# A change to a kernel

A Trainium2 kernel in Tile. Each change is traced through the code before it is run; then its result is given, and at the end why.

## The inputs

From the reference program:

~~~python
D_MODEL = 1024
BATCH = 1
SEQ = 256
DEPTH = 2
GRID_W = 64
CTX_LEN = 256
MIX_WIDTH = D_MODEL
N_BRANCH = 3
HEAD_DIM = 128
ATT_HEADS = MIX_WIDTH // HEAD_DIM
ATT_KV_HEADS = ATT_HEADS // 4
ATT_WIDTH = ATT_HEADS * HEAD_DIM
KV_WIDTH = ATT_KV_HEADS * HEAD_DIM
Q_BLOCK = 128
ROPE_THETA = 10000.0
HG_KDIM = 128
HG_HEADS = MIX_WIDTH // HG_KDIM
HG_VDIM = MIX_WIDTH // HG_HEADS
HG_KWIDTH = HG_HEADS * HG_KDIM
HG_VWIDTH = HG_HEADS * HG_VDIM
HG_CHUNK = 64
HG_MIN_F = 1e-6
HY_WIDTH = MIX_WIDTH
HY_ORDER = 2
HY_SHORT = 3
HY_BANDS = 16
HY_EMB = 1 + 2 * HY_BANDS
HY_FILTER_HIDDEN = 64
HY_FAST_DECAY = 0.3
HY_SLOW_DECAY = 1.5
HY_TARGET = 1e-2
HY_MIN_DECAY = math.log(HY_TARGET) / HY_SLOW_DECAY
HY_MAX_DECAY = math.log(HY_TARGET) / HY_FAST_DECAY
D_FF = 4 * D_MODEL
EPS = 1e-6
F32 = jnp.float32
IN_TOTAL = (ATT_WIDTH + 2 * KV_WIDTH + 3 * HG_KWIDTH + 2 * HG_VWIDTH
            + (HY_ORDER + 1) * HY_WIDTH + N_BRANCH * D_MODEL)
_first_inputs = setup_inputs
~~~

The reference program's inputs, by name, type and shape:

~~~text
x: float32 [1, 256, 1024]
c: float32 [1, 1024]
ctx: float32 [1, 256, 1024]
c_ctx: float32 [1024]
ada_w: float32 [2, 1024, 6144]
ada_b: float32 [2, 6144]
norm1_g: float32 [2, 1024]
norm2_g: float32 [2, 1024]
w_in: float32 [2, 1024, 12800]
q_norm_g: float32 [2, 128]
k_norm_g: float32 [2, 128]
hg_lb_raw: float32 [2, 2, 1024]
hg_norm_g: float32 [2, 128]
hy_short_w: float32 [2, 3, 3072]
hy_short_b: float32 [2, 3072]
hy_filt_w1: float32 [2, 33, 64]
hy_filt_b1: float32 [2, 64]
hy_filt_w2: float32 [2, 64, 64]
hy_filt_b2: float32 [2, 64]
hy_filt_w3: float32 [2, 64, 4096]
hy_freq: float32 [2, 2, 64]
hy_bias: float32 [2, 2, 1024]
w_branch: float32 [2, 3, 1024, 1024]
w_out: float32 [2, 1024, 1024]
w_mlp1: float32 [2, 1024, 4096]
w_mlp2: float32 [2, 4096, 1024]
~~~

## The kernel

This version passes the check below. Parts that the changes do not touch are left out, as marked.

~~~python
import heapq
import math
import re
from contextlib import ExitStack, contextmanager
from itertools import chain, islice
from types import SimpleNamespace
import numpy as np
import concourse.bass as bass
import concourse.tile as tile
from concourse import mybir
from concourse.masks import make_identity
F32 = mybir.dt.float32
F32R = mybir.dt.float32r
U8 = mybir.dt.uint8
BF16 = mybir.dt.bfloat16
AF = mybir.ActivationFunctionType
ALU = mybir.AluOpType
AX = mybir.AxisListType
P = 128
D = 1024
KT = D // P
NL = 256
NC = 256
NT = NL + NC
DEPTH = 2
HEADS = 8
EPS = 1e-6
MIN_F = 1e-6
ATT_SCALE = P ** -0.5
C_Q, C_K, C_V = 0, 1024, 1280
C_HQ, C_HF, C_HB, C_HI, C_HG = 1536, 2560, 3584, 4608, 5632
C_HY = 6656
C_GT = 9728
PAR = {}
# ... lines 35 to 39 left out
NPAR = _off
RING = 62
WBUF = 4
LOOK = 4
FIRST = 9
AHEAD = 2
MARGIN = 16
WINDOW = 400
GATE = 8
EARLY = 4
UPRIO = -1500.0
CAPS = {"ring": RING, "raw": WBUF, "whi": WBUF, "wlo": WBUF, "small": 32, "psum": 8}
class VT:
    __slots__ = ("name", "shape", "dt", "pool", "real", "slot", "left", "writer", "readers", "end", "live", "n")
    def __init__(self, name, shape, dt, pool):
        self.name, self.shape, self.dt, self.pool = name, tuple(shape), dt, pool
        self.real = self.slot = None
        self.left = 0
        self.writer, self.readers = None, []
        self.end = 0.0
        self.live = False
class View:
    __slots__ = ("vt", "path", "shape")
    def __init__(self, vt, path=(), shape=None):
        self.vt, self.path, self.shape = vt, path, tuple(shape if shape is not None else vt.shape)
    def __getitem__(self, idx):
        ix = idx if isinstance(idx, tuple) else (idx,)
        shp = []
        for i, n in enumerate(self.shape):
            if i >= len(ix):
                shp.append(n)
            elif isinstance(ix[i], slice):
                shp.append(len(range(*ix[i].indices(n))))
        return View(self.vt, self.path + (("getitem", idx),), shp)
    def rearrange(self, pat, **kw):
        l, r = (x.strip() for x in pat.split("->"))
        tok = lambda x: [g.strip("()").split() for g in re.findall(r"\([^)]*\)|\S+", x)]
        size = dict(kw)
        for g, n in zip(tok(l), self.shape):
            known = [size[a] for a in g if a in size]
            for a in g:
                if a not in size:
                    size[a] = n // int(np.prod(known)) if known else n
        return View(self.vt, self.path + (("rearrange", (pat, kw)),), [int(np.prod([size[a] for a in g])) for g in tok(r)])
    def unsqueeze(self, d):
        shp = list(self.shape)
        shp.insert(d, 1)
        return View(self.vt, self.path + (("unsqueeze", d),), shp)
    def to_broadcast(self, shape):
        return View(self.vt, self.path + (("to_broadcast", shape),), shape)
    def ap(self):
        a = self.vt.real
        for m, x in self.path:
            if m == "getitem":
                a = a[x]
            elif m == "rearrange":
                a = a.rearrange(x[0], **x[1])
            else:
                a = getattr(a, m)(x)
        return a
    def free(self):
        return int(np.prod(self.shape[1:]))
class Op:
    __slots__ = ("eng", "calls", "cost", "prio", "succ", "ndep", "ready", "allocs", "uses", "start", "fin", "seq", "lat")
ENGS = ("tensor", "vector", "scalar", "gpsimd", "sync")
PSUM_CAP = {"pd": 3, "pm": 6}
HELD_CAP = {"att": 2, "adaps": 1, "po": 2, "fsum": 1, "ss": 1}
class Plan:
    def __init__(self, tc):
        self.tc, self.nc = tc, tc.nc
        self.ops = []
        self.prio = 0.0
        self.dprio = None
        self.act_after = None
        self.gate = None
        self.wip = None
        self.group = None
        self.engines = {e: EngProxy(self, e) for e in ENGS}
# ... lines 118 to 198 left out
    def schedule(self, caps, margin, window):
        SEM = 200.0
# ... lines 201 to 203 left out
        wait = {e: [] for e in ENGS}
# ... lines 205 to 331 left out
    def issue(self, order, alloc):
        for o in order:
            for vt in o.allocs:
                if vt.real is None:
                    alloc(vt)
            eng = getattr(self.nc, o.eng)
            for m, a, kw in o.calls:
                res = lambda v: v.ap() if isinstance(v, View) else v
                getattr(eng, m)(*[res(v) for v in a], **{k: res(v) for k, v in kw.items()})
class EngProxy:
    def __init__(self, plan, eng):
        self.plan, self.eng = plan, eng
    def __getattr__(self, m):
        def call(*a, **kw):
            p = self.plan
            if p.group is not None:
                p.group.append((m, a, kw))
                return None
            return p.record(self.eng, [(m, a, kw)])
        return call
class Job:
    def __init__(self, src, rhs, n, evac, kind="fm", pre=None, fill=1.0):
        self.src, self.rhs, self.n, self.evac = src, rhs, n, evac
        self.kind, self.pre, self.fill = kind, pre, fill
        self.raw = self.hi = self.lo = None
class Kern:
    def __init__(self, tc, ins, out, es, dbg=None):
        self.tc, self.ins, self.out = tc, ins, out
# ... lines 360 to 367 left out
        mk = lambda name, **kw: es.enter_context(tc.tile_pool(name=name, bufs=1, **kw))
# ... lines 369 to 372 left out
    def nm(self, s):
        self.uid += 1
        return f"{s}_{self.uid}"
    def alloc(self, vt):
        if vt.pool in ("pd", "pm"):
            vt.real = self.psum.tile(list(vt.shape), vt.dt, tag=f"bank{vt.slot}", name=vt.name)
        else:
            vt.real = self.slots.tile(list(vt.shape), vt.dt, tag=f"{vt.pool}{vt.slot}", name=vt.name)
    def V(self, shape, s, dt, pool):
        return View(VT(self.nm(s), shape, dt, pool))
    def T(self, s="t", dt=F32):
        return self.V([P, 512], s, dt, "ring")
    def R(self, s="r"):
        return self.T(s, F32R)
    def PM(self, s="pm"):
        return self.V([P, 512], s, F32, "pm")
    def PD(self, s="pd"):
        return self.V([P, 512], s, F32, "pd")
    def S(self, shape, s="s", dt=F32):
        return self.V(shape, s, dt, "small")
    def fixed(self, real, shape, name, dt):
        vt = VT(name, shape, dt, "const")
        vt.real = real
        return View(vt)
    def C(self, shape, name, dt=F32):
        return self.fixed(self.cpool.tile(shape, dt, tag=name, name=name), shape, name, dt)
    def DR(self, shape, name):
        return self.fixed(self.dpool.tile(shape, F32, name=name), shape, name, F32)
    def mm3(self, ps, w, x, start, stop, skip=False):
        kw = {"skip_group_check": True} if skip else {}
        mm = self.nc.tensor.matmul
        outer, self.plan.group = self.plan.group, []
        mm(ps, lhsT=w[1], rhs=x[0], start=start, stop=False, **kw)
        mm(ps, lhsT=w[0], rhs=x[0], start=False, stop=False, **kw)
        mm(ps, lhsT=w[0], rhs=x[1], start=False, stop=stop, **kw)
        g, self.plan.group = self.plan.group, outer
        if outer is not None:
            outer += g
            return None
        return self.plan.record("tensor", g)
    @contextmanager
    def together(self):
        self.plan.group = []
        yield
        g, self.plan.group = self.plan.group, None
        self.plan.record("tensor", g)
    def mmt(self, ps, x, w, start, stop):
        mm = self.nc.tensor.matmul
        self.plan.group = []
        mm(ps, lhsT=x[0], rhs=w[0], start=start, stop=False, skip_group_check=True)
        mm(ps, lhsT=x[1], rhs=w[0], start=False, stop=False, skip_group_check=True)
        mm(ps, lhsT=x[0], rhs=w[1], start=False, stop=stop, skip_group_check=True)
        g, self.plan.group = self.plan.group, None
        return self.plan.record("tensor", g)
    def split(self, src, hi, lo, pool_lo=False, vec_hi=False):
        if vec_hi:
            self.nc.vector.tensor_copy(hi, src)
        else:
            self.nc.scalar.copy(hi, src)
        (self.nc.gpsimd if pool_lo else self.nc.vector).tensor_tensor(out=lo, in0=src, in1=hi, op=ALU.subtract)
    def load_const(self, name, shape, split=False, q=None):
        q = q or self.nc.sync
        ap = self.ins[name]
        if not split:
            t = self.C(shape, name)
            q.dma_start(out=t, in_=ap)
            return t
        n = int(np.prod(shape[1:]))
        hi = self.C([P, n], name + "_hi", F32R)
        lo = self.C([P, n], name + "_lo", F32R)
        for i in range(0, n, 512):
            t = self.T("cst")
            q.dma_start(out=t, in_=ap[:, i:i + 512])
            self.split(t, hi[:, i:i + 512], lo[:, i:i + 512])
        return hi, lo
    def dump(self, name, ap):
        if name in self.dbg:
            self.nc.sync.dma_start(out=self.dbg[name], in_=ap)
    def spawn(self, gen, line=None, depth=2):
        self.plan.prio = self.cur * 1000.0 + 500.0
        hist = self.lines.setdefault(line, [])
        if line and len(hist) >= depth:
            self.plan.wip = hist[-depth]
        for _ in gen:
            pass
        self.plan.wip = None
        hist.append(self.plan.ops[-1])
    def fill(self, gen, j0, j1, steps):
        self.fillers.append([gen, j0, j1, steps, 0])
    def run_fillers(self, i):
        self.plan.prio = i * 1000.0 + 700.0
        for f in list(self.fillers):
            gen, j0, j1, steps, did = f
            want = steps * (i - j0 + 1) / (j1 - j0) if i < j1 else 1e9
            while f[4] < want:
                f[4] += 1
                try:
                    next(gen)
                except StopIteration:
                    self.fillers.remove(f)
                    break
    def run_jobs(self):
        heads = []
        for i, j in enumerate(self.jobs):
# ... lines 477 to 499 left out
            else:
# ... lines 501 to 504 left out
                for b, ps in enumerate(acc["ps"]):
                    for c in range(2):
                        tk = slice((2 * b + c) * P, (2 * b + c + 1) * P)
                        for k in range(4):
                            xh, xl = rhs[half * 4 + k]
# ... lines 510 to 512 left out
                res = acc["ps"] if half == 1 else None
            heads.append(head)
            if res is not None:
                self.plan.prio = (i - 3) * 1000.0
# ... lines 517 to 519 left out
    def tm_jobs(self, srcs, rhs, n, evac, **kw):
        acc = {}
        for h in range(2):
            j = Job(srcs[h], rhs, n, evac, kind="tm", **kw)
            j.half, j.acc = h, acc
            self.jobs.append(j)
    def fm(self, src, rhs, n, evac, **kw):
        self.jobs.append(Job(src, rhs, n, evac, **kw))
    def setup(self):
        nc, ins = self.nc, self.ins
        self.ident = self.C([P, P], "ident")
        make_identity(self.rnc, self.ident.vt.real)
        self.ones = self.C([P, P], "ones")
        nc.vector.memset(self.ones, 1.0 / 128.0)
        self.ones1 = self.C([P, 1], "ones1")
        nc.vector.memset(self.ones1, 1.0)
        self.eps = self.C([P, 1], "epsc")
        nc.vector.memset(self.eps, EPS)
        self.par = self.load_const("par", [P, NPAR])
    def late_consts(self):
        nc, ins = self.nc, self.ins
        self.rot = self.load_const("rot", [P, P])
        self.cos = self.load_const("ropec", [P, NL])
        self.sin = self.load_const("ropes", [P, NL])
        self.rmask = self.C([P, 512], "rmask")
        nc.vector.memset(self.rmask, 1.0)
        nc.vector.memset(self.rmask.rearrange("p (c t) -> p c t", t=P)[:, :, 0:1], 0.0)
        self.masks = self.C([P, 6, P], "masks", U8)
        for i in range(2):
            t = self.T("mskf")
            nc.sync.dma_start(out=t[:, :3 * P], in_=ins["masks"][:, i * 3 * P:(i + 1) * 3 * P])
            nc.vector.tensor_copy(self.masks[:, i * 3:(i + 1) * 3, :], t[:, :3 * P].rearrange("p (m x) -> p m x", m=3))
    def pv(self, name, i, w=1):
        o, tot = PAR[name]
        return self.par[:, o + i:o + i + w]
    def ada_prep(self):
        nc = self.nc
        cv = self.C([P, 16], "cv")
        nc.sync.dma_start(out=cv, in_=self.ins["cvec"])
        nc.vector.tensor_scalar(out=self.par[:, 0:32], in0=self.par[:, 0:32], scalar1=-0.5, scalar2=None, op0=ALU.mult)
        sg = self.S([P, 16], "csg")
        self.early = [nc.scalar.activation(out=sg, in_=cv, func=AF.Sigmoid)]
        self.cs = self.C([P, 8, 32], "cs")
        nc.vector.memset(self.cs, 0.0)
        nc.vector.tensor_tensor(out=self.cs[:, :, 0:2], in0=cv.rearrange("p (k v) -> p k v", v=2),
                                in1=sg.rearrange("p (k v) -> p k v", v=2), op=ALU.mult)
        self.modb = [[self.C([P, 16, 2], f"mod{l}_{b}") for b in range(3)] for l in range(DEPTH)]
        self.amod = [[self.C([P, 8, 2], f"amod{l}_{w}") for w in range(2)] for l in range(DEPTH)]
    def modsl(self, l, c, n):
        return self.modb[l][c // 16][:, c % 16:c % 16 + n, :]
    def ada_rows(self):
        nc = self.nc
        pt = self.PM("cst")
        t = self.S([P, 16], "csv")
        nc.vector.tensor_copy(t.rearrange("p (v k) -> p k v", k=8), self.cs[:, :, 0:2])
        nc.tensor.transpose(pt[:16, :P], t, self.ident)
        t = self.T("csr")
        nc.scalar.copy(t[:16, :P], pt[:16, :P])
        dr = self.DR([16, P], "crow")
        nc.sync.dma_start(out=dr, in_=t[:16, :P])
        self.crow = self.C([P, 2, D], "crowb")
        nc.sync.dma_start(out=self.crow.rearrange("p v x -> p (v x)"),
                          in_=dr.rearrange("r x -> (r x)").unsqueeze(0).to_broadcast([P, 2 * D]))
    def ada_vec(self, l, c0, c1):
        nc = self.nc
        for ch in range(c0, c1):
            w = self.V([P, D], "adav", F32, "raw")
            nc.sync.dma_start(out=w, in_=self.ins[f"ada_t{l}"][ch - (16 if l == 0 else 0)])
            o = PAR["adab"][0] + l * 48 + ch
            m = self.modb[l][ch // 16][:, ch % 16, :]
            for v in range(2):
                junk = self.V([P, D], "junk", BF16, "ring")
                nc.vector.scalar_tensor_tensor(out=junk, in0=w, scalar=1.0, in1=self.crow[:, v, :], op0=ALU.mult, op1=ALU.mult,
                                               accum_out=m[:, v:v + 1])
            nc.vector.tensor_scalar(out=m, in0=m, scalar1=self.par[:, o:o + 1], scalar2=None, op0=ALU.add)
            for which, chunk, g in ((0, 8, "n1g"), (1, 32, "n2g")):
                if chunk <= ch < chunk + 8:
                    nc.vector.tensor_scalar(out=self.amod[l][which][:, ch - chunk, :], in0=m, scalar1=1.0,
                                            scalar2=self.pv(g, l * 8 + ch - chunk), op0=ALU.add, op1=ALU.mult)
            yield
    def ada_bank(self, l, b, wide=True):
        nc = self.nc
        ps = self.PM("adaps")
        for k in range(8):
            ws = []
            for j in range(0, 4, 2 if wide else 1):
                n = 1024 if wide else 512
                w = self.V([P, n], "adaw", F32, "raw" if wide else "ring")
                c0 = (4 * b + j) * 512
                nc.sync.dma_start(out=w, in_=self.ins["ada_w"][l, k * P:(k + 1) * P, c0:c0 + n])
                ws += [w[:, i:i + 512] for i in range(0, n, 512)]
            with self.together():
                for j in range(4):
                    nc.tensor.matmul(ps[32 * j:32 * j + 32, :], lhsT=self.cs[:, k, :], rhs=ws[j], start=k == 0, stop=k == 7)
            yield 100
        sb = self.T("adas")
        nc.scalar.copy(sb, ps)
        pt = self.PM("adat")
        for c in range(4):
            nc.tensor.transpose(pt[:, c * P:(c + 1) * P], sb[:, c * P:(c + 1) * P], self.ident)
        o = PAR["adab"][0] + l * 48 + b * 16
        nc.vector.tensor_tensor(
# ... lines 622 to 631 left out
    def norm_acc(self, m, xt, n):
        nc = self.nc
        sq = self.T("sq")[:, :n]
        nc.scalar.activation(out=sq, in_=xt, func=AF.Square, scale=1.0 / math.sqrt(8.0))
        if m == 0:
            self.sqa = sq
        elif m < 7:
            nc.gpsimd.tensor_tensor(out=self.sqa, in0=self.sqa, in1=sq, op=ALU.add)
        else:
            self.ss = self.PM("ss")
            nc.tensor.matmul(self.ss[:, :n], lhsT=self.ones, rhs=self.sqa, start=True, stop=False)
            nc.tensor.matmul(self.ss[:, :n], lhsT=self.ones, rhs=sq, start=False, stop=True)
    def rstd(self, ps, n, newton=True):
        nc = self.nc
        r = self.T("rstd")[:, :n]
        nc.scalar.activation(out=r, in_=ps, func=AF.Ln, bias=self.eps)
        nc.scalar.activation(out=r, in_=r, func=AF.Exp, scale=-0.5)
        if newton:
            t = self.T("nwt")[:, :n]
            nc.vector.tensor_tensor(out=t, in0=r, in1=r, op=ALU.mult)
            nc.vector.scalar_tensor_tensor(out=t, in0=ps, scalar=EPS, in1=t, op0=ALU.add, op1=ALU.mult)
            nc.vector.tensor_scalar(out=t, in0=t, scalar1=-0.5, scalar2=1.5, op0=ALU.mult, op1=ALU.add)
            nc.vector.tensor_tensor(out=r, in0=r, in1=t, op=ALU.mult)
        return r
    def norm_apply(self, l, which, x, n):
        nc = self.nc
        r = self.rstd(self.ss[:, :n], n, newton=False)
        t = self.T("nwt")[:, :n]
        nc.vector.scalar_tensor_tensor(out=t, in0=self.ss[:, :n], scalar=EPS, in1=r, op0=ALU.add, op1=ALU.mult)
        nc.vector.tensor_tensor(out=t, in0=t, in1=r, op=ALU.mult)
        nc.vector.scalar_tensor_tensor(out=r, in0=t, scalar=-3.0, in1=r, op0=ALU.add, op1=ALU.mult)
        A = self.amod[l][which]
        B = self.modsl(l, which * 24, 8)
        h = []
        for k in range(8):
            y, hi, lo = self.T("y"), self.R("hhi"), self.R("hlo")
            for v in range(n // 256):
                sl = slice(v * 256, (v + 1) * 256)
                nc.vector.scalar_tensor_tensor(out=y[:, sl], in0=r[:, sl], scalar=A[:, k, v:v + 1], in1=x[k][:, sl],
                                               op0=ALU.mult, op1=ALU.mult)
                nc.scalar.activation(out=hi[:, sl], in_=y[:, sl], func=AF.Identity, bias=B[:, k, v:v + 1])
                nc.vector.scalar_tensor_tensor(out=lo[:, sl], in0=y[:, sl], scalar=B[:, k, v:v + 1], in1=hi[:, sl],
                                               op0=ALU.add, op1=ALU.subtract)
            h.append((hi, lo))
        self.h = h
    def filter_tiles(self):
        self.hd = [[[self.DR([P, 1024], f"hd{l}_{o}_{b}") for b in range(4)] for o in range(2)] for l in range(DEPTH)]
        self.fr = [self.C([P, 16], f"fr{l}") for l in range(DEPTH)]
    def filter_consts(self):
        self.dft = self.load_const("dft", [P, 4 * P], split=True)
        yield 0
        self.idft = self.load_const("idft", [P, 4 * NL], split=True)
        yield 0
    def sine(self, ps, bcol, fcol, rows):
        nc = self.nc
        n = 256
        a = self.T("sina")[:rows, :n]
        nc.vector.tensor_scalar(out=a, in0=ps, scalar1=bcol, scalar2=fcol, op0=ALU.add, op1=ALU.mult)
        t = self.T("sint")[:rows, :n]
        magic = 12582912.0
        nc.vector.tensor_scalar(out=t, in0=a, scalar1=1.0 / (2 * math.pi), scalar2=magic, op0=ALU.mult, op1=ALU.add)
        nc.vector.tensor_scalar(out=t, in0=t, scalar1=magic, scalar2=None, op0=ALU.subtract)
        c1 = 6.28125
        c2 = float(np.float32(2 * math.pi - c1))
        nc.vector.scalar_tensor_tensor(out=a, in0=t, scalar=-c1, in1=a, op0=ALU.mult, op1=ALU.add)
        nc.vector.scalar_tensor_tensor(out=a, in0=t, scalar=-c2, in1=a, op0=ALU.mult, op1=ALU.add)
        nc.vector.tensor_scalar(out=a, in0=a, scalar1=3.1415925, scalar2=-3.1415925, op0=ALU.min, op1=ALU.max)
        o = self.T("sino")[:rows, :n]
        self.early.append(nc.scalar.activation(out=o, in_=a, func=AF.Sin))
        return o
    def filters_mlp(self, l):
        nc, ins = self.nc, self.ins
        w12 = self.T("w12")
        nc.sync.dma_start(out=w12[:, :452], in_=ins["fmlp"][l])
        zt = w12[:, 196:452]
        ps = self.PM("f1")
        nc.tensor.matmul(ps[:64, :256], lhsT=w12[:33, 0:64], rhs=zt[:33, :256], start=True, stop=True)
        h1 = self.sine(ps[:64, :256], w12[:64, 192:193], w12[:64, 193:194], 64)
        ps = self.PM("f2")
        nc.tensor.matmul(ps[:, :256], lhsT=w12[:64, 64:192], rhs=h1, start=True, stop=True)
        h2 = self.sine(ps[:, :256], w12[:, 194:195], w12[:, 195:196], P)
        keep = self.C([P, 256], f"h2_{l}", F32R)
        nc.vector.tensor_copy(keep, h2)
        nc.vector.tensor_tensor(out=keep[64:, :], in0=h2[64:, :], in1=keep[64:, :], op=ALU.subtract)
        return keep
    def filters_main(self, l, h2, late=()):
        nc, ins = self.nc, self.ins
        sums = self.PM("fsum")
        fc = []
        for half in range(2):
            t, hi, lo = self.T("fct"), self.R("fch"), self.R("fcl")
            nc.sync.dma_start(out=t, in_=ins["fcos"][:, half].rearrange("p k x -> p (k x)"))
            self.split(t, hi, lo)
            fc.append((hi, lo))
        for cq in range(4):
            win = []
            for dr in range(2):
                t = self.T("win")
                nc.sync.dma_start(out=t, in_=ins["window"][cq, dr])
                win.append(t)
            for o in range(2):
                w3, w3h, w3l = self.T("w3"), self.R("w3h"), self.R("w3l")
                nc.sync.dma_start(out=w3, in_=ins["hy_filt_w3"][l, cq, o])
                self.split(w3, w3h, w3l)
                fb = []
                for dr in range(2):
                    ps = self.PM("fps")
                    for half in range(2):
                        for i, w in enumerate((w3h, w3l)):
                            nc.tensor.matmul(ps[:, half * 256:(half + 1) * 256], lhsT=h2[:, half * P:(half + 1) * P],
                                             rhs=w[:, dr * 256:(dr + 1) * 256], start=i == 0, stop=i == 1)
                    t = self.T("ffb")
                    nc.vector.tensor_tensor(out=t, in0=ps, in1=win[dr], op=ALU.mult)
                    fb.append(t)
                s, d = self.T("fs"), self.T("fd")
                nc.gpsimd.tensor_tensor(out=s, in0=fb[0], in1=fb[1], op=ALU.add)
                nc.gpsimd.tensor_tensor(out=d, in0=fb[0], in1=fb[1], op=ALU.subtract)
                for t in fb:
                    nc.scalar.activation(out=t, in_=t, func=AF.Abs)
                nc.vector.tensor_tensor(out=fb[0], in0=fb[0], in1=fb[1], op=ALU.add)
                nc.gpsimd.tensor_tensor(out=fb[0][:, :256], in0=fb[0][:, :256], in1=fb[0][:, 256:], op=ALU.add)
                sd = []
                for t in (s, d):
                    hi, lo = self.R("fsh"), self.R("fsl")
                    self.split(t, hi, lo)
                    sd.append((hi, lo))
                with self.together():
                    for c in range(2):
                        i = o * 8 + cq * 2 + c
                        nc.tensor.matmul(sums[:, i:i + 1], lhsT=fb[0][:, c * P:(c + 1) * P], rhs=self.ones1, start=True, stop=True)
                prio, u = self.plan.prio, cq * 2 + o
                if u < len(late):
                    self.plan.prio = late[u]
                for kind in range(2):
                    ps = self.PM("fh")
                    for par in range(2):
                        for half in range(2):
                            fs = slice(kind * 256 + par * P, kind * 256 + (par + 1) * P)
                            self.mm3(ps[:, par * 256:(par + 1) * 256], [t[:, fs] for t in fc[half]],
                                     [t[:, half * 256:(half + 1) * 256] for t in sd[kind]], half == 0, half == 1)
                    t = self.T("fhs")
                    nc.scalar.copy(t, ps)
                    nc.scalar.dma_start(out=self.hd[l][o][cq][:, kind * 512:(kind + 1) * 512], in_=t)
                self.plan.prio = prio
                yield 0
        tmp = self.S([P, 16], "frt")
        nc.vector.tensor_scalar(out=tmp, in0=sums[:, 0:16], scalar1=EPS, scalar2=None, op0=ALU.add)
        nc.vector.reciprocal(out=self.fr[l], in_=tmp)
    def softplus_parts(self, z, n):
        nc = self.nc
        t = self.T("sp")[:, :n]
        nc.scalar.activation(out=t, in_=z, func=AF.Abs)
        nc.scalar.activation(out=t, in_=t, func=AF.Exp, scale=-1.0)
        nc.scalar.activation(out=t, in_=t, func=AF.Ln, bias=1.0)
        nc.vector.scalar_tensor_tensor(out=t, in0=z, scalar=0.0, in1=t, op0=ALU.min, op1=ALU.subtract)
        return t
    def hg_lower(self):
        nc = self.nc
        r = self.par[:, PAR["lbraw"][0]:PAR["lbraw"][0] + 32].rearrange("p (l x) -> p l x", l=2)
        mx = self.S([P, 16], "lbm")
        e = self.S([P, 2, 16], "lbe")
        nc.vector.tensor_tensor(out=mx, in0=r[:, 0], in1=r[:, 1], op=ALU.max)
        for i in range(2):
            nc.vector.tensor_tensor(out=e[:, i], in0=r[:, i], in1=mx, op=ALU.subtract)
        nc.scalar.activation(out=e, in_=e, func=AF.Exp)
        nc.vector.tensor_tensor(out=mx, in0=e[:, 0], in1=e[:, 1], op=ALU.add)
        nc.vector.reciprocal(out=mx, in_=mx)
        for i in range(2):
            nc.vector.tensor_tensor(out=e[:, i], in0=e[:, i], in1=mx, op=ALU.mult)
        self.lb = self.C([P, 16], "lb")
        self.olb = self.C([P, 16], "olb")
        nc.vector.tensor_tensor(out=self.lb, in0=e[:, 0], in1=e[:, 1], op=ALU.add)
        nc.vector.tensor_tensor(out=self.lb, in0=self.lb, in1=e[:, 0], op=ALU.subtract)
        nc.vector.tensor_scalar(out=self.olb, in0=self.lb, scalar1=-1.0, scalar2=1.0, op0=ALU.mult, op1=ALU.add)
    def hg_z(self, l, dr, hd, z):
        nc = self.nc
        ls = self.softplus_parts(z, 512)
# ... lines 809 to 822 left out
    def hg_scan(self, l, hd, st, nq, outs):
        nc = self.nc
        V, A, G, PE = nc.vector, nc.scalar, nc.gpsimd, nc.tensor
# ... lines 826 to 830 left out
        V.tensor_tensor_scan(out=cf, data0=self.rmask, data1=lf, initial=0.0, op0=ALU.mult, op1=ALU.add)
        V.tensor_tensor_scan(out=cb[:, ::-1], data0=self.rmask, data1=lb_[:, ::-1], initial=0.0, op0=ALU.mult, op1=ALU.add)
# ... lines 833 to 922 left out
        ps = self.PM("scd")
# ... lines 924 to 942 left out
        pss = self.PM("oss")
# ... lines 944 to 946 left out
        V.scalar_tensor_tensor(out=o[:, :nq], in0=po[:, :nq], scalar=self.pv("hgn", l), in1=sil[:, :nq], op0=ALU.mult, op1=ALU.mult)
        V.tensor_tensor(out=o[:, :nq], in0=o[:, :nq], in1=r, op=ALU.mult)
        self.dump(f"hg{l}_{hd}", o)
        yield 1300
    def hgrn_jobs(self, l, nq):
# ... lines 952 to 956 left out
        for pr in range(4):
            vt = {}
            def ev_v(pss, vt=vt):
                vt[0], vt[1] = self.T("v0"), self.T("v1")
                nc.scalar.copy(vt[0], pss[0])
                nc.scalar.copy(vt[1], pss[1])
            self.tm_jobs(wk(l, "tm", C_HI + pr * 256), rhs, 512, ev_v)
            for hd in (2 * pr, 2 * pr + 1):
                st[hd] = {"v": vt}
                def ev_z(z, hd=hd, dr=0):
                    s = st[hd]
                    s["kf" if dr == 0 else "kb"], s["lf" if dr == 0 else "lb"] = self.hg_z(l, dr, hd, z)
                def ev_q(z, hd=hd):
                    t = self.T("hq")
                    nc.scalar.copy(t[:, :nq], z)
                    st[hd]["q"] = t
                def ev_g(z, hd=hd):
                    t = self.softplus_parts(z, nq)
                    nc.scalar.activation(out=t, in_=t, func=AF.Exp)
                    nc.vector.tensor_tensor(out=t, in0=t, in1=z, op=ALU.mult)
                    st[hd]["sil"] = t
                    self.hg[hd] = self.T("hgo")
                    self.spawn(self.hg_scan(l, hd, st[hd], nq, self.hg), "hg", 3)
# ... lines 980 to 983 left out
    def hyena_unit(self, l, segs, u, outs):
        nc = self.nc
        V, A, G, PE = nc.vector, nc.scalar, nc.gpsimd, nc.tensor
# ... lines 987 to 989 left out
        one = segs[0][0] == segs[1][0]
# ... lines 991 to 1092 left out
    def rope_norm(self, raw, n, g, newton, outs):
        nc = self.nc
        V, A, G, PE = nc.vector, nc.scalar, nc.gpsimd, nc.tensor
        sq = self.T("qsq")[:, :n]
        A.activation(out=sq, in_=raw[:, :n], func=AF.Square)
        ps = self.PM("qss")
        PE.matmul(ps[:, :n], lhsT=self.ones, rhs=sq, start=True, stop=True)
        V.tensor_scalar(out=raw[:, :n], in0=raw[:, :n], scalar1=g, scalar2=None, op0=ALU.mult)
# ... lines 1101 to 1104 left out
        V.tensor_tensor(out=t[:, :NL], in0=pr[:, :NL], in1=self.sin, op=ALU.mult)
        G.tensor_tensor(out=raw[:, :NL], in0=raw[:, :NL], in1=self.cos, op=ALU.mult)
        G.tensor_tensor(out=raw[:, :NL], in0=raw[:, :NL], in1=t[:, :NL], op=ALU.add)
        V.tensor_tensor(out=raw[:, :n], in0=raw[:, :n], in1=r, op=ALU.mult)
        self.split(raw[:, :n], outs[0][:, :n], outs[1][:, :n])
        yield 2600
    def att_block(self, l, grp, qb, qs, ks, vs):
        nc = self.nc
        V, A, G, PE = nc.vector, nc.scalar, nc.gpsimd, nc.tensor
# ... lines 1114 to 1150 left out
    def att_jobs(self, l, nq):
# ... lines 1152 to 1156 left out
        for g in range(2):
            def ev_k(z, g=g):
                t = self.T("kraw")
                nc.scalar.copy(t, z)
                ks[g] = (self.R("khi"), self.R("klo"))
                self.spawn(self.rope_norm(t, 512, self.pv("kg", l), True, ks[g]))
            self.fm(self.win_src(l, "fm", C_K + g * P), rhs, 512, ev_k)
        def ev_v(pss):
            for b in range(2):
                vs[0][b], vs[1][b] = self.R("avh"), self.R("avl")
                self.split(pss[b], vs[0][b], vs[1][b])
        self.tm_jobs(self.win_src(l, "tm", C_V), rhs, 512, ev_v)
        for hd in range(8):
            def ev_q(z, hd=hd):
                t = self.T("qraw")
                nc.scalar.copy(t[:, :nq], z)
                qs[hd] = (self.R("qhi"), self.R("qlo"))
                self.att[hd] = self.T("atto")
                self.spawn(self.rope_norm(t, nq, self.pv("qg", l), False, qs[hd]))
                if hd % 4 == 3:
                    for qb in range(nq // P):
                        self.spawn(self.att_block(l, hd // 4, qb, qs, ks, vs), "att", 2)
            self.fm(self.win_src(l, "fm", C_Q + hd * P), rhs, nq, ev_q)
    def sigmoid(self, z, n):
        t = self.softplus_parts(z, n)
        self.nc.scalar.activation(out=t, in_=t, func=AF.Exp)
        return t
# ... lines 1184 to 1189 left out
            def split_act(br=br):
                pass
                acts[br] = []
                t = (self.att, self.hg, self.hy)[br]
                for k in range(8):
                    hi, lo = self.R("ahi"), self.R("alo")
                    self.split(t[k][:, :nq], hi[:, :nq], lo[:, :nq], pool_lo=(k % 2 == 1))
                    acts[br].append((hi, lo))
            def ev_g(z, br=br, m=0):
                gates[br, m] = self.sigmoid(z, nq)
            def ev_b(z, br=br, m=0, bi=bi):
                g = gates[br, m]
                nc.vector.tensor_tensor(out=g, in0=g, in1=z, op=ALU.mult)
                if bi == 0:
                    self.mrg[m] = g
                else:
                    nc.gpsimd.tensor_tensor(out=self.mrg[m], in0=self.mrg[m], in1=g, op=ALU.add)
                if bi == 2:
                    hi, lo = self.R("mhi"), self.R("mlo")
                    self.split(self.mrg[m], hi[:, :nq], lo[:, :nq])
                    self.mact[m] = (hi, lo)
# ... lines 1211 to 1221 left out
    def resid(self, l, m, ps, ga, nq, xsrc, xdst, extra=None):
# ... lines 1223 to 1235 left out
    def out_jobs(self, l, nq, xsrc, xdst):
        def pre():
            self.x = {}
        for m in range(8):
            def ev(z, m=m):
                xn = self.resid(l, m, z, 2, nq, xsrc, xdst)
                self.x[m] = xn[:, :nq]
                self.norm_acc(m, xn[:, :nq], nq)
            self.fm(self.ins["w_out"][l, m], lambda: [self.mact[k] for k in range(8)], nq, ev, pre=pre if m == 0 else None)
    def mlp_jobs(self, l, nq, xsrc, xdst, nxt):
        nc = self.nc
        acts, acc = {}, {}
        def pre():
            self.norm_apply(l, 1, self.x, nq)
        def w1(lo_, hi_):
            for qd, m in [(i // 8, i % 8) for i in range(lo_, hi_)]:
                def ev(z, m=m, qd=qd):
                    t = self.T("relu")[:, :nq]
                    nc.scalar.activation(out=t, in_=z, func=AF.Relu)
                    nc.vector.tensor_tensor(out=t, in0=t, in1=t, op=ALU.mult)
                    hi, lo = self.R("ghi"), self.R("glo")
                    self.split(t, hi[:, :nq], lo[:, :nq], pool_lo=(m % 2 == 1))
                    acts[qd, m] = (hi, lo)
                self.fm(self.ins["w_mlp1"][l, qd * 8 + m], lambda: self.h, nq, ev, pre=pre if (qd, m) == (0, 0) else None)
        def w2(qd):
            for m in range(8):
                def ev(z, m=m):
                    if qd == 0:
                        acc[m] = self.T("macc")[:, :nq]
                        nc.scalar.copy(acc[m], z)
                    elif qd < 3:
                        nc.vector.tensor_tensor(out=acc[m], in0=acc[m], in1=z, op=ALU.add)
                    else:
# ... lines 1269 to 1271 left out
                        if nxt:
                            self.x[m] = xn[:, :nq]
                            self.norm_acc(m, xn[:, :nq], nq)
                self.fm(self.ins["w_mlp2"][l, qd, m], lambda: [acts[qd, k] for k in range(8)], nq, ev)
        w1(0, 8 + AHEAD)
        for qd in range(4):
            w2(qd)
            if qd < 3:
                w1(8 * (qd + 1) + AHEAD, min(8 * (qd + 2) + AHEAD, 32))
    def win_src(self, l, kind, col):
        if kind == "fm":
            return self.ins["w_in"][l, col // P]
        return [self.ins["w_tm"][l, {C_V: 0}.get(col, 1 + (col - C_HI) // 256), h] for h in range(2)]
    def build(self):
        nc = self.nc
        pl = self.plan
        pl.prio = -9e6
        self.setup()
        self.ada_prep()
        self.ada_rows()
        h2 = [self.filters_mlp(l) for l in range(DEPTH)]
        pre = nc.scalar.preload_act_table_set("natural_log_exp_and_others")
        for i in self.early:
            i.succ.append(pre)
            pre.ndep += 1
        pl.act_after = pre
        self.xd = [[self.DR([P, 512], f"xd{i}_{m}") for m in range(8)] for i in range(3)]
        self.filter_tiles()
        filt, ada = self.filters_main(0, h2[0]), self.ada_bank(0, 0, wide=False)
        for i in range(FIRST):
            pl.dprio, pl.prio = -7e6, UPRIO
# ... lines 1303 to 1305 left out
        for m in range(8):
            t = self.T("x0")
            nc.sync.dma_start(out=t, in_=self.ins["xT"][m])
            self.x[m] = t
            self.norm_acc(m, t, 512)
        pl.dprio, pl.prio = -5e6, -7e6
        for _ in ada:
            pass
        for _ in range(9 - FIRST):
            pl.dprio, pl.prio = -4e6, UPRIO
            next(filt, None)
        pl.dprio = None
        pl.prio = -6e5
        self.hg_lower()
        self.late_consts()
        pl.prio = -5e5
        self.norm_apply(0, 0, self.x, 512)
        self.fill(self.filter_consts(), 8, 20, 8)
        self.fill(self.ada_vec(0, 16, 40), 84, 126, 25)
        self.mact, self.mrg = {}, {}
        xd = self.xd
        xsrcs = [self.ins["xT"], xd[0], xd[1], xd[2]]
        for l in range(DEPTH):
            nq = 512 if l == 0 else 256
            last = l == DEPTH - 1
            self.hgrn_jobs(l, nq)
            if l > 0:
                first = [j for j in self.jobs if j.kind == "tm"][-8]
                def pre(l=l):
                    pass
                    self.norm_apply(l, 0, self.x, 512)
# ... lines 1337 to 1344 left out
            if last:
                self.fill(self.ada_vec(1, 40, 48), mark, mark + 48, 9)
            if not last:
                n = len(self.jobs)
                self.fill(self.ada_vec(0, 40, 48), mark + 4, n - 20, 9)
                self.fill(self.ada_vec(1, 0, 40), mark + 4, n - 8, 41)
                late = [(mark + 3) * 1000.0] * EARLY + [(n + 3) * 1000.0] * (8 - EARLY)
                gen = self.filters_main(l + 1, h2[l + 1], late)
                self.fill(islice(gen, EARLY), mark - 8, mark - 2, EARLY + 1)
                self.fill(gen, n - 14, n - 4, 10 - EARLY)
        self.run_jobs()
        order = self.plan.schedule(CAPS, MARGIN, WINDOW)
        self.plan.issue(order, self.alloc)
def nqb_last(l):
    return 3 if l == 0 else 1
def body(tc, ins, out, dbg=None):
    with ExitStack() as es:
        es.enter_context(tc.manual_schedule())
        Kern(tc, ins, out, es, dbg).build()
def _consts():
# ... lines 1365 to 1373 left out
    grp = [plus[:128], minus[:128], plus[128:], minus[128:]]
    c["dft"] = np.concatenate([g[:, :128].T for g in grp], axis=1)
    c["idft"] = np.concatenate([g / 512.0 for g in grp], axis=1)
    tau = om[None, :] * t[:, None]
    fc = np.stack([np.cos(tau), -np.sin(tau)])
    c["fcos"] = fc.reshape(2, 2, 128, 256).transpose(2, 1, 0, 3)
    tl = np.linspace(0.0, 1.0, n, dtype=np.float32)[:, None]
    w = np.float32(2.0 * math.pi / n) * np.arange(n, dtype=np.float32)[:, None]
    f = np.linspace(1e-4, 15, 16, dtype=np.float32)[None, :]
    c["zfeat"] = np.concatenate([tl, np.cos(f * w), -np.sin(f * w)], axis=-1).T
    lo, hi = math.log(1e-2) / 1.5, math.log(1e-2) / 0.3
    deltas = np.abs(np.linspace(lo, hi, D, dtype=np.float32))
    win = np.exp(-tl * deltas)
    w0b = win[:128].copy()
    w0b[0] = 0.0
    c["window"] = np.stack([np.stack([win[:128], win[128:]]), np.stack([w0b, win[128:]])]).reshape(2, 2, P, 4, 256).transpose(3, 0, 2, 1, 4).reshape(4, 2, P, 512)
    inv = (10000.0 ** (-np.arange(0, 64, 2, dtype=np.float32) / 64)).astype(np.float32)
    row = np.repeat(np.arange(4), 64).astype(np.float32)
    col = np.tile(np.arange(64), 4).astype(np.float32)
    ar, ac = row[:, None] * inv, col[:, None] * inv
    ang = np.concatenate([ar, ar, ac, ac], axis=-1)
    c["ropec"], c["ropes"] = np.cos(ang).T, np.sin(ang).T
    rot = np.zeros((P, P))
    for b in (0, 64):
        for i in range(32):
            rot[b + i + 32, b + i] = -1.0
            rot[b + i, b + i + 32] = 1.0
    c["rot"] = rot
    c = {k: np.ascontiguousarray(v, dtype=np.float32) for k, v in c.items()}
    s, tt = np.meshgrid(np.arange(P), np.arange(P), indexing="ij")
    same = lambda b: s // b == tt // b
    c["masks"] = np.stack([same(64), same(32), same(16), same(8) & (s < tt), same(8) & (s > tt), s == tt],
                          axis=1).astype(np.float32).reshape(P, 6 * P)
    return c
def layout(inp):
    a = {k: np.asarray(v) for k, v in inp.items()}
    d = _consts()
    pc = lambda v: v.reshape(v.shape[:-1] + (-1, P))
    xt = np.concatenate([a["x"][0], a["ctx"][0]], axis=0)
    d["xT"] = xt.T.reshape(KT, P, NT)
    d["cvec"] = np.stack([a["c"][0], a["c_ctx"]], axis=-1).reshape(KT, P, 2).transpose(1, 0, 2).reshape(P, 16)
    d["ada_w"] = a["ada_w"][:1, :, :2048]
    wt = a["ada_w"].transpose(0, 2, 1).reshape(DEPTH * 48, P, D)
    d["ada_t0"], d["ada_t1"] = wt[16:48], wt[48:]
    tile_w = lambda w: w.reshape(DEPTH, KT, P, -1, P).transpose(0, 3, 2, 1, 4).reshape(DEPTH, -1, P, KT * P)
    d["w_in"] = tile_w(a["w_in"])
    cols = np.concatenate([a["w_in"][:, :, C_V:C_V + 256], a["w_in"][:, :, C_HI:C_HI + 1024]], axis=2)
    d["w_tm"] = cols.reshape(DEPTH, 2, 4, P, 5, 256).transpose(0, 4, 1, 3, 2, 5).reshape(DEPTH, 5, 2, P, 1024)
    d["w_branch"] = np.stack([tile_w(a["w_branch"][:, b]) for b in range(3)], axis=1)
    d["w_out"] = tile_w(a["w_out"])
    d["w_mlp1"] = tile_w(a["w_mlp1"])
    d["w_mlp2"] = np.stack([tile_w(a["w_mlp2"][:, q * D:(q + 1) * D]) for q in range(4)], axis=1)
    fv = np.stack([a["hy_filt_b1"], a["hy_freq"][:, 0], a["hy_filt_b2"], a["hy_freq"][:, 1]], axis=-1)
    fm = np.zeros((DEPTH, P, 452), np.float32)
    fm[:, :33, 0:64] = a["hy_filt_w1"]
    fm[:, :64, 64:128] = fm[:, :64, 128:192] = a["hy_filt_w2"]
    fm[:, :64, 192:196] = fm[:, 64:, 192:196] = fv
    fm[:, :33, 196:452] = d.pop("zfeat")
    d["fmlp"] = fm
    w3 = a["hy_filt_w3"].reshape(DEPTH, 64, 2, 2, 4, 256).transpose(0, 4, 2, 1, 3, 5).reshape(DEPTH, 4, 2, 64, 512)
    d["hy_filt_w3"] = np.concatenate([w3, w3], axis=3)
    par = np.zeros((P, NPAR), np.float32)
    def put(name, v):
        o, w = PAR[name]
        par[:, o:o + w] = v.reshape(w, P).T
    for name, key in (("n1g", "norm1_g"), ("n2g", "norm2_g"), ("qg", "q_norm_g"), ("kg", "k_norm_g"),
                      ("lbraw", "hg_lb_raw"), ("hgn", "hg_norm_g"), ("sw", "hy_short_w"), ("sb", "hy_short_b"),
# ... lines 1441 to 1444 left out
def kernel(**inputs):
# ... lines 1446 to 1449 left out
    for name, a in layout(inputs).items():
        arrays[f"in_{name}"] = a
        aps[name] = nc.dram_tensor(f"in_{name}", a.shape, mybir.dt.from_np(a.dtype), kind="ExternalInput").ap()
    out = nc.dram_tensor("out_0", (KT, P, NL), F32, kind="ExternalOutput").ap()
    with tile.TileContext(nc) as tc:
        body(tc, aps, out)
    r = _run(nc, [arrays], core_ids=[0])
    got = r.results[0]["out_0"]
    return np.ascontiguousarray(got.reshape(D, NL).T).reshape(1, NL, D)
~~~

## The check

Each version is built for the chip and then run in the instruction-level simulator with its race detector on. The run must end, and the outputs must be finite and agree with the reference within bounds. A version can fail by a data race, a semaphore race, a deadlock, NaN or inf, wrong values, a read of memory that it has not written, or a refusal by the build. The simulator fills memory that was never written with NaN and refuses most reads of bytes that still belong to an earlier tile. Tile gives a tile its slot at its first write; tiles of one tag take their slots in the order in which the code first writes them, while other ready work may be reordered; a deadlock over slots is found when the kernel is built.

## Change 1, to the kernel above

~~~diff
--- before.py
+++ after.py
@@ -549,6 +549,7 @@
             t = self.T("mskf")
             nc.sync.dma_start(out=t[:, :3 * P], in_=ins["masks"][:, i * 3 * P:(i + 1) * 3 * P])
             nc.vector.tensor_copy(self.masks[:, i * 3:(i + 1) * 3, :], t[:, :3 * P].rearrange("p (m x) -> p m x", m=3))
+        yield
     def pv(self, name, i, w=1):
         o, tot = PAR[name]
         return self.par[:, o + i:o + i + w]
@@ -580,6 +581,7 @@
         self.crow = self.C([P, 2, D], "crowb")
         nc.sync.dma_start(out=self.crow.rearrange("p v x -> p (v x)"),
                           in_=dr.rearrange("r x -> (r x)").unsqueeze(0).to_broadcast([P, 2 * D]))
+        yield
     def ada_vec(self, l, c0, c1):
         nc = self.nc
         for ch in range(c0, c1):
@@ -682,12 +684,12 @@
         yield 0
         self.idft = self.load_const("idft", [P, 4 * NL], split=True)
         yield 0
-    def sine(self, ps, bcol, fcol, rows):
-        nc = self.nc
-        n = 256
-        a = self.T("sina")[:rows, :n]
-        nc.vector.tensor_scalar(out=a, in0=ps, scalar1=bcol, scalar2=fcol, op0=ALU.add, op1=ALU.mult)
-        t = self.T("sint")[:rows, :n]
+    def sine(self, parts, n):
+        nc = self.nc
+        a = self.T("sina")[:, :n]
+        for i, (ps, bcol, fcol) in enumerate(parts):
+            nc.vector.tensor_scalar(out=a[:, i * 256:(i + 1) * 256], in0=ps, scalar1=bcol, scalar2=fcol, op0=ALU.add, op1=ALU.mult)
+        t = self.T("sint")[:, :n]
         magic = 12582912.0
         nc.vector.tensor_scalar(out=t, in0=a, scalar1=1.0 / (2 * math.pi), scalar2=magic, op0=ALU.mult, op1=ALU.add)
         nc.vector.tensor_scalar(out=t, in0=t, scalar1=magic, scalar2=None, op0=ALU.subtract)
@@ -696,24 +698,30 @@
         nc.vector.scalar_tensor_tensor(out=a, in0=t, scalar=-c1, in1=a, op0=ALU.mult, op1=ALU.add)
         nc.vector.scalar_tensor_tensor(out=a, in0=t, scalar=-c2, in1=a, op0=ALU.mult, op1=ALU.add)
         nc.vector.tensor_scalar(out=a, in0=a, scalar1=3.1415925, scalar2=-3.1415925, op0=ALU.min, op1=ALU.max)
-        o = self.T("sino")[:rows, :n]
+        o = self.T("sino")[:, :n]
         self.early.append(nc.scalar.activation(out=o, in_=a, func=AF.Sin))
         return o
-    def filters_mlp(self, l):
+    def filters_mlp(self):
         nc, ins = self.nc, self.ins
-        w12 = self.T("w12")
-        nc.sync.dma_start(out=w12[:, :452], in_=ins["fmlp"][l])
-        zt = w12[:, 196:452]
+        w = self.V([P, 1024], "w12", F32, "raw")
+        nc.sync.dma_start(out=w[:, :518], in_=ins["fmlp"])
+        col = lambda i: w[:, 512 + i:513 + i]
         ps = self.PM("f1")
-        nc.tensor.matmul(ps[:64, :256], lhsT=w12[:33, 0:64], rhs=zt[:33, :256], start=True, stop=True)
-        h1 = self.sine(ps[:64, :256], w12[:64, 192:193], w12[:64, 193:194], 64)
+        with self.together():
+            for l in range(DEPTH):
+                nc.tensor.matmul(ps[64 * l:64 * l + 64, :256], lhsT=w[:33, 64 * l:64 * l + 64], rhs=w[:33, 256:512],
+                                 start=True, stop=True)
+        h1 = self.sine([(ps[:, :256], col(0), col(1))], 256)
         ps = self.PM("f2")
-        nc.tensor.matmul(ps[:, :256], lhsT=w12[:64, 64:192], rhs=h1, start=True, stop=True)
-        h2 = self.sine(ps[:, :256], w12[:, 194:195], w12[:, 195:196], P)
-        keep = self.C([P, 256], f"h2_{l}", F32R)
-        nc.vector.tensor_copy(keep, h2)
+        with self.together():
+            for l in range(DEPTH):
+                nc.tensor.matmul(ps[:, 256 * l:256 * l + 256], lhsT=w[64 * l:64 * l + 64, 128:256], rhs=h1[64 * l:64 * l + 64, :],
+                                 start=True, stop=True)
+        h2 = self.sine([(ps[:, 256 * l:256 * l + 256], col(2 + 2 * l), col(3 + 2 * l)) for l in range(DEPTH)], 512)
+        keep = self.C([P, 512], "h2", F32R)
+        nc.scalar.copy(keep, h2)
         nc.vector.tensor_tensor(out=keep[64:, :], in0=h2[64:, :], in1=keep[64:, :], op=ALU.subtract)
-        return keep
+        return [keep[:, 256 * l:256 * l + 256] for l in range(DEPTH)]
     def filters_main(self, l, h2, late=()):
         nc, ins = self.nc, self.ins
         sums = self.PM("fsum")
@@ -724,11 +732,8 @@
             self.split(t, hi, lo)
             fc.append((hi, lo))
         for cq in range(4):
-            win = []
-            for dr in range(2):
-                t = self.T("win")
-                nc.sync.dma_start(out=t, in_=ins["window"][cq, dr])
-                win.append(t)
+            win = self.T("win")
+            nc.sync.dma_start(out=win, in_=ins["window"][cq])
             for o in range(2):
                 w3, w3h, w3l = self.T("w3"), self.R("w3h"), self.R("w3l")
                 nc.sync.dma_start(out=w3, in_=ins["hy_filt_w3"][l, cq, o])
@@ -741,7 +746,9 @@
                             nc.tensor.matmul(ps[:, half * 256:(half + 1) * 256], lhsT=h2[:, half * P:(half + 1) * P],
                                              rhs=w[:, dr * 256:(dr + 1) * 256], start=i == 0, stop=i == 1)
                     t = self.T("ffb")
-                    nc.vector.tensor_tensor(out=t, in0=ps, in1=win[dr], op=ALU.mult)
+                    nc.vector.tensor_tensor(out=t, in0=ps, in1=win, op=ALU.mult)
+                    if dr == 1:
+                        nc.gpsimd.memset(t[0:1, 0:256], 0.0)
                     fb.append(t)
                 s, d = self.T("fs"), self.T("fd")
                 nc.gpsimd.tensor_tensor(out=s, in0=fb[0], in1=fb[1], op=ALU.add)
@@ -1288,8 +1295,7 @@
         pl.prio = -9e6
         self.setup()
         self.ada_prep()
-        self.ada_rows()
-        h2 = [self.filters_mlp(l) for l in range(DEPTH)]
+        h2 = self.filters_mlp()
         pre = nc.scalar.preload_act_table_set("natural_log_exp_and_others")
         for i in self.early:
             i.succ.append(pre)
@@ -1317,10 +1323,11 @@
         pl.dprio = None
         pl.prio = -6e5
         self.hg_lower()
-        self.late_consts()
+        self.fill(self.late_consts(), 0, 2, 1)
         pl.prio = -5e5
         self.norm_apply(0, 0, self.x, 512)
         self.fill(self.filter_consts(), 8, 20, 8)
+        self.fill(self.ada_rows(), 60, 62, 1)
         self.fill(self.ada_vec(0, 16, 40), 84, 126, 25)
         self.mact, self.mrg = {}, {}
         xd = self.xd
@@ -1384,9 +1391,7 @@
     lo, hi = math.log(1e-2) / 1.5, math.log(1e-2) / 0.3
     deltas = np.abs(np.linspace(lo, hi, D, dtype=np.float32))
     win = np.exp(-tl * deltas)
-    w0b = win[:128].copy()
-    w0b[0] = 0.0
-    c["window"] = np.stack([np.stack([win[:128], win[128:]]), np.stack([w0b, win[128:]])]).reshape(2, 2, P, 4, 256).transpose(3, 0, 2, 1, 4).reshape(4, 2, P, 512)
+    c["window"] = win.reshape(2, P, 4, 256).transpose(2, 1, 0, 3).reshape(4, P, 512)
     inv = (10000.0 ** (-np.arange(0, 64, 2, dtype=np.float32) / 64)).astype(np.float32)
     row = np.repeat(np.arange(4), 64).astype(np.float32)
     col = np.tile(np.arange(64), 4).astype(np.float32)
@@ -1423,12 +1428,15 @@
     d["w_out"] = tile_w(a["w_out"])
     d["w_mlp1"] = tile_w(a["w_mlp1"])
     d["w_mlp2"] = np.stack([tile_w(a["w_mlp2"][:, q * D:(q + 1) * D]) for q in range(4)], axis=1)
-    fv = np.stack([a["hy_filt_b1"], a["hy_freq"][:, 0], a["hy_filt_b2"], a["hy_freq"][:, 1]], axis=-1)
-    fm = np.zeros((DEPTH, P, 452), np.float32)
-    fm[:, :33, 0:64] = a["hy_filt_w1"]
-    fm[:, :64, 64:128] = fm[:, :64, 128:192] = a["hy_filt_w2"]
-    fm[:, :64, 192:196] = fm[:, 64:, 192:196] = fv
-    fm[:, :33, 196:452] = d.pop("zfeat")
+    fm = np.zeros((P, 518), np.float32)
+    fm[:33, 256:512] = d.pop("zfeat")
+    for l in range(DEPTH):
+        r = slice(64 * l, 64 * l + 64)
+        fm[:33, r] = a["hy_filt_w1"][l]
+        fm[r, 128:192] = fm[r, 192:256] = a["hy_filt_w2"][l]
+        fm[r, 512], fm[r, 513] = a["hy_filt_b1"][l], a["hy_freq"][l, 0]
+        for i, v in ((2, a["hy_filt_b2"][l]), (3, a["hy_freq"][l, 1])):
+            fm[:64, 512 + 2 * l + i] = fm[64:, 512 + 2 * l + i] = v
     d["fmlp"] = fm
     w3 = a["hy_filt_w3"].reshape(DEPTH, 64, 2, 2, 4, 256).transpose(0, 4, 2, 1, 3, 5).reshape(DEPTH, 4, 2, 64, 512)
     d["hy_filt_w3"] = np.concatenate([w3, w3], axis=3)
~~~

### Trace

1. Hunks in order.
 - `late_consts` and `ada_rows` each gain a trailing `yield` and become generators.
 - `sine` takes a list of `(ps, bcol, fcol)` and a width, and works on all 128 partitions.
 - `filters_mlp` serves both layers: one `raw` tile `w12` of [P, 1024], one `f1` bank, one `f2` bank, one const `h2` [P, 512].
 - `filters_main` uses one `win` tile per `cq` and adds a gpsimd memset of `t[0:1, 0:256]` for `dr == 1`.
 - `build` calls `filters_mlp()` once and moves `late_consts` to filler 0..2 and `ada_rows` to filler 60..62.
 - `_consts` drops the direction axis of `window`; `layout` packs `fmlp` as [128, 518].

2. Does the `late_consts` generator run in time? `self.fill(self.late_consts(), 0, 2, 1)` gives at i=0 `want = 1*1/2 = 0.5`. With `f[4] = 0` it is entered once, and one `next` runs everything before the only `yield`. At i=1 want is 1.0 and f[4] is 1, so nothing runs; at i=2 want is 1e9, and StopIteration removes it. `self.rmask` is read first in `hg_scan`, which `ev_g` spawns after a tm pair and further jobs; `cos` and `sin` are read in `rope_norm`. The exact place of `run_fillers` in `run_jobs` is left out. On the printed lines the constants are recorded at job 0, ahead of those readers.

3. Does `ada_rows` run before `ada_vec`? At i=60 want is 0.5, so the whole body is recorded, `self.crow` included. The only printed reader is `in1=self.crow[:, v, :]` in `ada_vec`, whose first filler starts at 84; the others start at `mark + 4` or later, and `mark` is on left-out lines. The input `self.cs` is written in `ada_prep`. The ScalarE copy now comes after the table preload, and the Trainium skill's ScalarE page says copy is filler in every table set. This one closes.

4. Are the packed `fmlp` bytes right? `w[:33, 64l:64l+64]` is w1 of layer l, and `w[:33, 256:512]` is zfeat. Rows 64l..64l+63 of columns 128:192 and 192:256 both hold w2 of that layer. Columns 512 and 513 hold b1 and freq, stacked by layer over the partitions. For l=0, `col(2)` and `col(3)` are 514 and 515; for l=1, `col(4)` and `col(5)` are 516 and 517. The loop writes `512 + 2l + i` with i in {2, 3}, which gives the same four. The width of 518 covers them, and the DMA writes `w[:, :518]`, so every read byte is written. The [P, 1024] F32 shape equals other `raw` tiles such as `adav`.

5. `f1`: for l=0 the output is `ps[0:64, :256]`, for l=1 `ps[64:128, :256]`. Both have K=33 from partition 0 and M=64. Could the second `start=True` clear the first's bits? The zero region is per 32-partition quadrant: quadrants 0-1 against 2-3, hence disjoint. These are different column tiles of one row position, and the PSUM page allows such tiles into one bank at once on disjoint partitions. `sine` then reads `ps[:, :256]`, all of it written. No fault here.

6. `f2`, with numbers. For l=0: `lhsT=w[0:64, 128:256]`, `rhs=h1[0:64, :]`, output `ps[:, 0:256]`. For l=1: `lhsT=w[64:128, 128:256]`, `rhs=h1[64:128, :]`, output `ps[:, 256:512]`. Each has K=64 and M=128. The operands start at SBUF partitions 0 and 64, so the two matmuls sit on row tiles (0,0) and (64,0). Outputs: `PM` makes one [P, 512] F32 tile, 512*4 = 2048 bytes, exactly one bank. Both matmuls write that bank on all four quadrants, in disjoint columns.

7. Does anything separate them? They are recorded inside `with self.together():`, and `issue` emits a group's calls one after another on TensorE. There is no access to `ps` between them and no data dependency: l=1 reads neither l=0's columns nor its weights. So no wait from another engine falls between. Queue order remains. The Trainium skill's PSUM page states that different row tiles may not access the same bank at the same time, that software must synchronize them, and that two such writes into one bank and quadrant raised the collision error at 4 or more fp32 columns; here there are 256. The tensor engine page adds that tiles on different row groups run concurrently, starting about 4 ns apart. Does in-order completion of matmuls rescue it? No: overlap in time is what collides, not completion order. Tile's tracking gives two TensorE instructions queue order only, which does not suffice across row tiles.

8. Did the removed code have this? Before, each layer had its own `f2` tile with K=64 from partition 0: one row tile. The exposure is new. The columns being disjoint does not help, since the rule goes by bank and quadrant. The `has_written` values would come out right anyway: l=1's first write clears bits only, and nothing accumulates afterwards.

9. After `f2`: `sine` with n=512 fills `a[:, 0:256]` and `a[:, 256:512]` from the two halves before the full-width ops. `nc.scalar.copy(keep, h2)` rounds to F32R, as `split` does with `nc.scalar.copy(hi, src)`. The subtract on `keep[64:, :]` has both inputs starting at partition 64. The returned slices [256l, 256l+256) suit `h2[:, half*P:...]`. Const bytes: 512*4 against 2*256*4, equal.

10. The window: the old direction 1 zeroed position 0, that is half 0, partition 0, all 256 channels. The memset on `t[0:1, 0:256]` clears the same elements of the product. `t` is SBUF F32, legal for GpSimd. The adds that read `fb[1]`, and the later Abs, follow it in record order on the same tile, so the tracked write precedes them. How `record` and `cost` treat the memset is left out. The new `window` transpose gives (cq, p, half, channel), matching `win` [P, 512].

11. Weighing: packing, window values, fillers and const sizes all hold on the printed lines. The one fault is the pair of `f2` matmuls on row tiles 0 and 64 writing one PSUM bank back to back with nothing between them. It sits near the start of the kernel and occurs on every schedule, because the pair is one group. The forecast is a PSUM bank conflict reported as a race; the remaining chance is that the check does not flag overlap between two TensorE writes, in which case the values would be right.

Verdict before the run: it fails with a data race (chance of passing: 27 in 100).

### Result

The version failed with a data race.

~~~text
PsumBankConflict: PSUM bank conflict (core 0): PE WRITE(f2_7_215) and the earlier PE WRITE(f2_7_215) both use PSUM bank 1, partitions 0-31, and nothing orders them: the earlier instruction is PE instruction #3 and engine PE is only synchronized with PE instructions through #2. PSUM collision: two Tensor Engine matmuls from different row tiles (stationary operands at SBUF partitions 0 and 64, tiling mode 64x128) write the same PSUM bank quadrant (partitions 0-127 and 0-127) without ordering. The PE array runs different row tiles of one tiling mode concurrently; on trn2 this is NRT error 1004 (PSUM_COLLISION) at 4 or more fp32 columns per matmul and silently wrong sums at 1-2 columns.
Prior Instruction I-216 :  PE Matmult wait:S[Activation_49]>=4 out=[dt.float32@f2_7_215_set:[[512, 128], [1, 256]]] in=[dt.float32@sino_6_205_set:[[512, 64], [1, 256]], dt.float32@w12_2_152_set+128:[[1024, 64], [1, 128]]] start_tensor_calc=True stop_tensor_calc=True tile_size=(64, 128) tile_position=(0, 0) 
Current Instruction I-217 :  PE Matmult out=[dt.float32@f2_7_215_set+256:[[512, 128], [1, 256]]] in=[dt.float32@sino_6_205_set+32768:[[512, 64], [1, 256]], dt.float32@w12_2_152_set+65664:[[1024, 64], [1, 128]]] start_tensor_calc=True stop_tensor_calc=True tile_size=(64, 128) tile_position=(64, 0)  update:S[PE_49]+=2
~~~

## Trying a fix

Steps 6 and 7 found this fault: I-216 and I-217 are the two `f2` matmuls, stationary operands at SBUF partitions 0 and 64, both writing bank 1 through `f2_7_215`, the second at column +256. Each row tile needs its own PSUM tile.

~~~diff
--- before.py
+++ after.py
@@ -713,10 +713,9 @@
                                  start=True, stop=True)
         h1 = self.sine([(ps[:, :256], col(0), col(1))], 256)
-        ps = self.PM("f2")
-        with self.together():
-            for l in range(DEPTH):
-                nc.tensor.matmul(ps[:, 256 * l:256 * l + 256], lhsT=w[64 * l:64 * l + 64, 128:256], rhs=h1[64 * l:64 * l + 64, :],
-                                 start=True, stop=True)
-        h2 = self.sine([(ps[:, 256 * l:256 * l + 256], col(2 + 2 * l), col(3 + 2 * l)) for l in range(DEPTH)], 512)
+        pss = [self.PM("f2") for l in range(DEPTH)]
+        for l in range(DEPTH):
+            nc.tensor.matmul(pss[l][:, :256], lhsT=w[64 * l:64 * l + 64, 128:256], rhs=h1[64 * l:64 * l + 64, :],
+                             start=True, stop=True)
+        h2 = self.sine([(pss[l][:, :256], col(2 + 2 * l), col(3 + 2 * l)) for l in range(DEPTH)], 512)
         keep = self.C([P, 512], "h2", F32R)
         nc.scalar.copy(keep, h2)
~~~

Two live PSUM tiles occupy different banks, and reuse of one bank would wait for the VectorE read, so the row tiles no longer collide. `sine` already takes one source per part and keeps its widths. One more `pm` tile is needed, as in the kernel before the change, against a cap of 6. The remaining risk is a second fault that the early stop hid, in the moved fillers or the new memset, whose handling rests on left-out lines. Chance of passing: 85 in 100.

The patched version passed the check.

The pass confirms that separate `f2` tiles close the collision and that nothing it hid stopped the check; the patched version was not run on a chip. This cures the fault. It gives up the shared `f2` bank and the grouping of the two matmuls, and keeps the rest of the change, including their two row tiles. No other printed pair calls for mending: the `f1` matmuls share one row tile. The grouping was not tested apart from the shared bank. Separate tiles are one cure, not the only one that the rule allows: a wait between the two writes, or operands on one row tile, would also keep them apart.

## Why change 1 failed

The rule that decides it is on the Trainium skill's PSUM page: matmuls on different row tiles must not write one bank and quadrant at the same time, and software has to keep them apart. Before the change both layers read from partition 0, one row tile, and each had its own `f2` tile. The page measured this collision on trn2 hardware; this kernel on a chip was not run.

The trace in hindsight. Steps 6 and 7 decided it. Step 3 has one slip: not all the other `ada_vec` fillers start at `mark + 4` or later, since `self.fill(self.ada_vec(1, 40, 48), mark, mark + 48, 9)` starts at the last layer's `mark`; the result does not turn on it.

The result settles the doubt left in step 11: the checker does flag two TensorE writes from different row tiles.

The patched version leaves the `f1` pair of step 5, the window and memset of step 10 and the fillers of steps 2 and 3 as they were, and it passed, so the check raised nothing against them. Step 2 rested on left-out `run_jobs` lines, step 3 on the unprinted `mark`, and step 10 left `record` and `cost` open.

To carry over. When a change merges matmuls with K below 128 so that their operands start at different SBUF partitions and fall on different row tiles, check that their outputs do not share a PSUM bank and quadrant, unless a wait orders the writes; disjoint columns and TensorE queue order do not keep row tiles apart.
